# A change to a kernel

A Trainium2 kernel in raw Bass. Each change is traced through the code before it is run; then its result is given, and at the end why.

## The inputs

From the reference program:

~~~python
D_MODEL = 1024
BATCH = 1
SEQ = 1024
DEPTH = 1
DEC_BATCH = 8
DEC_SEQ = 1
PAST_LEN = 2048
PAGE_SIZE = 128
N_HEADS = 8
HEAD_DIM = 64
N_KV_HEADS = 2
GROUP = N_HEADS // N_KV_HEADS
ROT_DIM = HEAD_DIM // 4
ROPE_THETA = 500000.0
CMP_BLOCK = 32
CMP_STRIDE = 16
CMP_HIDDEN = 64
SEL_BLOCK = 64
N_SEL = 16
SEL_FORCE = 1.0e6
WINDOW = 512
Q_BLOCK = 128
D_RNN = D_MODEL
RNN_BLOCKS = 8
RNN_BW = D_RNN // RNN_BLOCKS
CONV_W = 4
RG_C = 8.0
N_EXPERTS = 64
TOP_K = 6
D_EXPERT = 256
D_SHARED = 256
ROUTED_SCALE = 2.5
MOE_BLOCK = 128
DN_ALPHA = (2.0 * DEPTH) ** 0.25
DN_BETA = (8.0 * DEPTH) ** -0.25
LN_EPS = 1e-5
Q_WIDTH = N_HEADS * HEAD_DIM
KV_WIDTH = 2 * N_KV_HEADS * HEAD_DIM
IN_SPLITS = (Q_WIDTH, KV_WIDTH, KV_WIDTH, KV_WIDTH, 3 * N_HEADS, D_RNN, D_RNN, D_MODEL, D_MODEL)
N_IN = sum(IN_SPLITS)
F32 = jnp.float32
kernel_name = 'hybrid_nsa_rglru_moe_deepnorm_step'
~~~

The reference program's inputs, by name, type and shape:

~~~text
x_prompt: float32 [1, 1024, 1024]
x_sample: float32 [8, 1, 1024]
cache_cmp_kv: float32 [1, 160, 128, 2, 2, 64]
cache_sel_kv: float32 [1, 160, 128, 2, 2, 64]
cache_win_kv: float32 [1, 8, 512, 2, 2, 64]
state_conv: float32 [1, 8, 3, 1024]
state_rnn: float32 [1, 8, 1024]
page_table: int32 [8, 16]
w_in: float32 [1, 1024, 5400]
conv_w: float32 [1, 4, 1024]
conv_b: float32 [1, 1024]
w_rg_a: float32 [1, 8, 128, 128]
b_rg_a: float32 [1, 1024]
w_rg_i: float32 [1, 8, 128, 128]
b_rg_i: float32 [1, 1024]
lru_lambda: float32 [1, 1024]
cmp_pos_k: float32 [1, 32, 64]
cmp_pos_v: float32 [1, 32, 64]
w_cmp_k1: float32 [1, 32, 64, 64]
w_cmp_k2: float32 [1, 64, 64]
w_cmp_v1: float32 [1, 32, 64, 64]
w_cmp_v2: float32 [1, 64, 64]
w_branch_attn: float32 [1, 512, 1024]
w_branch_rnn: float32 [1, 1024, 1024]
w_out: float32 [1, 1024, 1024]
ln1_g: float32 [1, 1024]
ln1_b: float32 [1, 1024]
w_router: float32 [1, 1024, 64]
router_bias: float32 [1, 64]
w_exp_gate: float32 [1, 64, 1024, 256]
w_exp_up: float32 [1, 64, 1024, 256]
w_exp_down: float32 [1, 64, 256, 1024]
w_sh_gate: float32 [1, 1024, 256]
w_sh_up: float32 [1, 1024, 256]
w_sh_down: float32 [1, 256, 1024]
ln2_g: float32 [1, 1024]
ln2_b: float32 [1, 1024]
~~~

## The kernel

This version passes the check below. Parts that the changes do not touch are left out, as marked.

~~~python
from contextlib import ExitStack
import numpy as np
import concourse.bass as bass
from concourse import mybir
F32 = mybir.dt.float32
I32 = mybir.dt.int32
U32 = mybir.dt.uint32
ALU = mybir.AluOpType
ACT = mybir.ActivationFunctionType
AX = mybir.AxisListType.X
P = 128
D = 1024
KT = D // P
SEQ = 1024
BD = 8
NTOK = SEQ + BD
NT = SEQ // P + 1
# ... lines 18 to 30 left out
CH = NTOK // 3
# ... lines 32 to 77 left out
class Engine:
    def __init__(self, eng, chain, met, others):
        self.eng, self.chain, self.met, self.others = eng, chain, met, others
        self.count, self.last, self.meets = {}, None, 0
    def do(self, ins, sem=None):
        sem = self.chain if sem is None else sem
        ins.then_inc(sem, 1)
        self.count[sem.name] = self.count.get(sem.name, 0) + 1
        self.last = (sem, self.count[sem.name])
    def settle(self):
        if self.last:
            self.eng.wait_ge(*self.last)
    def step(self, ins, sem=None):
# ... lines 91 to 100 left out
def attention_plan():
    units, per, qk, rel = [], {}, 0, 0
    G, lo = 0, 0
    for i in range(7, -1, -1):
        units.append(dict(i=i, kind="c", n=2, group=None, after=None))
        for j in range(4):
# ... lines 107 to 111 left out
            for p, (kind, c, t0, n) in enumerate(parts):
                u = dict(i=i, j=j, kind=kind, chunk=c, t0=t0, n=n, group=G, last=p == len(parts) - 1)
# ... lines 114 to 125 left out
UNITS = attention_plan()
NU = len(UNITS)
LAG = 6
def counts(first):
    at, n = [], 0
    for u in UNITS:
# ... lines 132 to 134 left out
CHUNKED = [u["kind"] != "c" and u["last"] and u["i"] >= 4 for u in UNITS]
N_MX = counts(lambda u: 1)
REL = {k: sum(CHUNKED[:k + 1]) for k in range(NU)}
N_COEF = counts(lambda u: 1 if u["kind"] == "c" else u["last"])
N_PT = counts(lambda u: 1 if u["kind"] == "c" else 2)
N_PT1 = counts(lambda u: u["kind"] != "c")
def last_of(k):
    while UNITS[k]["kind"] != "c" and not UNITS[k]["last"]:
        k += 1
    return k
def build(nc, a, o, x1_dram, y_dram):
    ctx = ExitStack()
    with ctx:
        arena = ctx.enter_context(nc.sbuf_tensor("arena", [P, 52736], F32))
        PS = ctx.enter_context(nc.psum_tensor("PS", [P, 8, 512], F32))
        names = {}
        def sem(name):
            if name not in names:
                names[name] = ctx.enter_context(nc.semaphore(name))
            return names[name]
# ... lines 155 to 173 left out
        xT = at(4000, KT, NTOK)
        AT = at(12256, 4, NTOK)
# ... lines 176 to 186 left out
        kvT = at(33200, 2, NTOK)
        kvraw = at(35264, NT, 3 * KV)
        qT = at(42176, 4, NTOK)
        qrT = at(46304, 4, NTOK)
# ... lines 191 to 237 left out
        assert 34744 + 508 <= 33200 + NTOK + SEQ
# ... lines 239 to 256 left out
        RT = at(EB, KT, NTOK)
        mT = at(EB + 8256, KT, NTOK)
# ... lines 259 to 261 left out
        xc = at(E0 + 1060, NTOK)
        gg = at(E0 + 2092, 2, NTOK)
        rr, aa, th, ii, vv, hs = (at(E0 + 4156 + k * NTOK, NTOK) for k in range(6))
# ... lines 265 to 271 left out
        sg = at(E0 + 8256, 2, NTOK)
        m1 = at(E0 + 8256 + 2064, NTOK)
        x1T = at(4000, KT, NTOK)
# ... lines 275 to 279 left out
        assert E0 == 30784 and E0 + 8256 + 3 * NTOK <= 42400
# ... lines 281 to 284 left out
        shT = at(21472, 2, NTOK)
        sil = at(41088, NTOK)
# ... lines 287 to 346 left out
        tokT_ready = sem("tokT_ready")
# ... lines 348 to 355 left out
        scale_done = sem("scale_done")
        pt_done = sem("pt_done")
        pt_ev = [sem("pt_ev0"), sem("pt_ev1")]
# ... lines 359 to 362 left out
        for name in ("gu_mm", "gu_free", "wex", "wexd", "xg", "xgT_mm", "xgT_ev", "yd", "ix", "pg"):
# ... lines 364 to 384 left out
        GP = [slice(0, 64), slice(64, 128)]
# ... lines 386 to 390 left out
        before = {n: 2 * NT + 3 * (2 + n // 2) + n + (1 if n % 2 == 0 else 3) for n in range(8)}
# ... lines 392 to 401 left out
        for b, (kind, _) in enumerate(stream):
            filled[b % RING] += 32 if kind == "wa" else 16
# ... lines 404 to 408 left out
        def _(sp):
# ... lines 410 to 430 left out
            for kv in range(2):
                w1 = a["w1k" if kv == 0 else "w1v"].rearrange("(m p q) d f -> q m d p f", m=2, p=8, q=2)
                for q in range(2):
                    for m in range(2):
                        sp.dma_start(W1[GP[q], kv, :, m * 64:m * 64 + 64], w1[q, m]).then_inc(s_w1, 16)
# ... lines 436 to 470 left out
            for b, (kind, c0) in enumerate(stream):
# ... lines 472 to 476 left out
                if kind == "wa":
                    for g in range(2):
                        sp.dma_start(ring[GP[g], s, 0:4, :],
                                     a["w_branch_attn"].rearrange("(g j d) n -> g d j n", g=2, j=4)[g, :, :, c0:c0 + P]).then_inc(s_ring[s], 16)
                else:
                    w = a["w_in"] if kind == "in" else a["w_branch_rnn"]
                    sp.dma_start(ring[:, s, :, :], w[:, c0:c0 + P].rearrange("(k p) n -> p k n", p=P)).then_inc(s_ring[s], 16)
# ... lines 484 to 543 left out
            ytok = y_dram.rearrange("b p d -> (b p) d")[0:NTOK * 8, :].rearrange("(t k) d -> t k d", k=8)
# ... lines 545 to 565 left out
        def _(pe):
            E = Engine(pe, sem("pe_chain"), met[0], met[1:])
            mm = nc.tensor.matmul
# ... lines 569 to 585 left out
            def turn_tile(m, groups):
                t = ORDER[m]
                n = rows_of(t)
                for g3 in groups:
# ... lines 590 to 605 left out
                    turned_into.append([(tokT_ready, E.count[tok_turned.name])])
            def project_cmp(t, k):
                return mm(PS[:, t % 4, 0:KV + 24], xT[:, k, t * P:(t + 1) * P], wta[:, k, :], start=k == 0, stop=k == KT - 1)
            def project_sample():
                strips = [(0, 0, wtb, 0, 256), (1, 0, wtb, 256, 512), (2, 0, wtb, 512, 896), (3, 0, wtb, 896, 1024), (3, 128, wta, 0, 280)]
                for k in range(KT):
                    for q, at_, w, c0, c1 in strips:
                        ins = mm(PS[32 * q:32 * q + BD, 5, at_:at_ + c1 - c0], xT[:, k, SEQ:NTOK], w[:, k, c0:c1], start=k == 0 and at_ == 0, stop=k == KT - 1, skip_group_check=True)
# ... lines 614 to 624 left out
            def cmp_hidden():
                pe.wait_ge(sem("ct_a"), 8)
                pe.wait_ge(sem("ct_d"), 8)
                for kv in range(2):
                    for p in range(8):
                        ins = mm(PS[:, 4, kv * 132:(kv + 1) * 132], W1[:, kv, p, :],
                                 hTp[:, p, 2 * kv:2 * kv + 2, :].rearrange("p g n -> p (g n)"), start=p == 0, stop=p == 7)
                E.do(ins, cmp_mm)
            def cmp_out():
                pe.wait_ge(cmp_ev, 1)
                for g in range(2):
                    mm(PS[GP[g], 5, 0:63], W2[0:64, 0, :], gh[0:64, g, :], start=True, stop=True)
                for g in range(2):
                    ins = mm(PS[g * 64:g * 64 + 63, 5, 256 + g * 64:256 + g * 64 + 64], gh[0:64, 2 + g, :], W2[0:64, 1, :], start=True, stop=True)
# ... lines 639 to 641 left out
            pe.wait_ge(s_wta, 48)
            for t in range(NT - 1):
                pe.wait_ge(xT_ready, 2 * t + 2)
                if t >= 4:
                    pe.wait_ge(cmpc_ev, t - 3)
                for k in range(KT):
                    ins = project_cmp(t, k)
                    if k == 3 and t:
                        turn_x(t + 1)
                E.do(ins, cmpc_mm)
                if t == 0:
                    turn_x(1)
            pe.wait_ge(xT_ready, 2 * NT)
            pe.wait_ge(s_wtb, 2 * KT * 16)
            E.do(project_sample(), tok_mm)
            pe.wait_ge(cmpc_ev, NT - 1)
            for j in range(NT - 1):
                t = ORDER[j + 1]
                if j >= 2:
                    pe.wait_ge(tok_ev, j)
                for c in range(2):
                    for k in range(KT):
                        ins = mm(PS[:, 2 * (j % 2) + c, :], xT[:, k, t * P:(t + 1) * P], wtb[:, k, c * 512:(c + 1) * 512], start=k == 0, stop=k == KT - 1)
                        if (c, k) == (0, 1) and j == 6:
                            cmp_hidden()
                        if (c, k) == (0, 1) and j == 7:
                            cmp_out()
                        if (c, k) in ((0, 3), (0, 7), (1, 3)):
                            turn_tile(j, ({(0, 3): 0, (0, 7): 1, (1, 3): 2}[c, k],))
                        if (c, k) in ((0, 5), (1, 5)) and j in CT_AT:
                            cmp_turn(CT_AT[j] + c)
                E.do(ins, tok_mm)
            def scores(k):
                u = UNITS[k]
                i, b = u["i"], 2 * (k % 2)
                q = slice(i * P, (i + 1) * P)
                if k == 0:
                    pe.wait_ge(cmp_ev, 2)
                    pe.wait_ge(tokT_ready, 3 * NT - 3)
                    pe.wait_ge(tok_ev, NT - 1)
                if k == 1:
                    pe.wait_ge(tok_ev, NT)
                if k >= 2:
                    pe.wait_ge(exp_done, k - 1)
                if u["kind"] == "c":
                    for j in range(4):
                        for g in range(2):
                            ins = mm(PS[:, b + g, j * 64:j * 64 + 63], qT[GP[g], j, q], kcp[GP[g], :], start=True, stop=True)
                else:
                    col = 0 if u["kind"] == "s" else 1
                    c0, n = u["t0"] * P, u["n"] * P
                    for g in range(2):
                        ins = mm(PS[:, b + g, 0:n], qrT[GP[g], u["j"], q], kvT[GP[g], col, c0:c0 + n], start=True, stop=True)
                E.do(ins, qk_done)
            def turn_probs(k):
                u = UNITS[k]
                pe.wait_ge(scale_done, k + 1)
                if k:
                    pe.wait_ge(pt_ev[0], k)
                if u["kind"] == "c":
                    for j in range(4):
                        src = kvraw[:, 1 + 4 * (u["i"] % 2) + j, 0:P]
                        ins = turn(PS[:, 4, j * P:(j + 1) * P], src, P)
                    E.do(ins, pt_done)
                else:
                    for g in range(2):
                        if g and N_PT1[k] > 1:
                            pe.wait_ge(pt_ev[1], N_PT1[k] - 1)
                        for c in range(u["n"]):
                            ins = turn(PS[:, 4 + g, c * P:(c + 1) * P], probs(u)[:, g, c, :], P)
                        E.do(ins, pt_done)
            def values(k):
                u = UNITS[k]
                i, bank = u["i"], 6 + u["i"] % 2
                pe.wait_ge(pt_ev[0], k + 1)
                if u["kind"] == "c":
                    if i <= 5:
                        pe.wait_ge(o_ev, 6 - i)
                    ins = mm(PS[:, bank, :], vcp[:, :], PTs[:, k % 2, 0, :], start=True, stop=False, skip_group_check=True)
                else:
                    pe.wait_ge(pt_ev[1], N_PT1[k])
                    c0 = 384 if u["kind"] == "s" else 640
                    j = u["j"]
                    for c in range(u["n"]):
                        for g in range(2):
                            ins = mm(PS[GP[g], bank, j * P:(j + 1) * P], kvtok(u["t0"] + c)[:, c0 + g * 64:c0 + g * 64 + 64],
                                     PTs[:, k % 2, g, c * P:(c + 1) * P], start=False, stop=u["last"] and c == u["n"] - 1, skip_group_check=True)
                E.do(ins, pv_done)
            for k in range(NU + LAG + 1):
                if k == 2:
                    pe.wait_ge(tokT_ready, 3 * NT - 2)
                if k < NU:
                    scores(k)
                if k == 0:
                    turn_tile(NT - 1, (2,))
                if k == 4:
                    turn_tile(NT - 1, (0, 1))
                if k == LAG:
                    pe.wait_ge(tokT_ready, 3 * NT)
                if 0 <= k - LAG < NU:
                    turn_probs(k - LAG)
                if 0 <= k - LAG - 1:
                    values(k - LAG - 1)
            E.arrive()
            def ct_bank(key):
                n = ct_at[key]
                if n >= 3:
                    pe.wait_ge(sem("ct_a"), PC + n - 2)
                    pe.wait_ge(sem("ct_d"), PC + n - 2)
                if n == 2:
                    pe.wait_ge(o_ev, 8)
                return CT_BANKS[n % 3]
            def ct_taken(key):
                pe.wait_ge(sem("ct_a"), PC + ct_at[key] + 1)
                pe.wait_ge(sem("ct_d"), PC + ct_at[key] + 1)
            def pv(b, probs, v, first=False, last=False):
                r = 32 * (b % 4)
                return mm(PS[r:r + 8, 7, (b // 4) * P:(b // 4 + 1) * P], probs, v, start=first, stop=last, skip_group_check=True)
            def window_turn(b):
                if b == 0:
                    pe.wait_ge(sem("win_in"), 16 * BD)
                bank = ct_bank(("w", b))
                for t in range(4):
                    ins = turn(PS[:, bank, t * P:(t + 1) * P], wKV[:, b, t, 0:P], P)
                E.do(ins, sem("ct_done"))
            def window_scores(b):
                ct_taken(("w", b))
                if b == 0:
                    pe.wait_ge(sem("dve_met"), 1)
                ins = mm(PS[0:64, 1, :], qz[:, 1, b, :], wkT[:, b % 2, :], start=b == 0, stop=b == BD - 1)
                E.do(ins, sem("dk_used"))
            def own_scores():
                for c, col in ((510, 1), (511, 0)):
                    for b in range(BD):
                        ins = mm(PS[0:64, 7, c:c + 1], qz[:, 1, b, :], kvT[:, col, SEQ + b:SEQ + b + 1], start=b == 0, stop=b == BD - 1)
                E.do(ins, sem("ds_done"))
            def own_values(slot, cols, first):
                for b in range(BD):
                    probs = pself[0:8, 2, b * 8:b * 8 + 8] if slot else sm_self[0:8, b * 8:b * 8 + 8]
                    ins = pv(b, probs, kvtok(8)[0:BD, cols:cols + P], first=first and b < 4)
                return ins
            def cmp_turn(b):
                W = WIN_AT.get(b - 1, ())
                if b < 2:
                    pe.wait_ge(sem(f"pg{b}"), 16)
                else:
                    pe.wait_ge(sem(f"pg{b % 2}"), 16 * (b // 2 + 1))
                for u in range(8):
                    h, q = u // 2, u % 2
                    bank = ct_bank(("c", b, u))
                    for c in range(4):
# ... lines 793 to 800 left out
            def cmp_hidden(b):
# ... lines 802 to 804 left out
                for kv in range(2):
                    for p in range(8):
                        ins = mm(PS[:, 2 + b % 2, kv * 256:(kv + 1) * 256], W1[:, kv, p, :], hTc[b % 2][:, p, kv, :], start=p == 0, stop=p == 7)
                E.do(ins, sem("dh_done"))
            def cmp_out(b):
# ... lines 810 to 812 left out
                for g in range(2):
                    mm(PS[GP[g], 4, 0:127], W2[0:64, 0, :], ghs[0:64, g, :], start=True, stop=True)
                for g in range(2):
                    ins = mm(PS[0:127, 4, 256 + g * 64:256 + g * 64 + 64], ghs[0:64, 2 + g, :], W2[0:64, 1, :], start=True, stop=True)
# ... lines 817 to 868 left out
            def sel_scores(m):
# ... lines 870 to 873 left out
                E.do(mm(PS[0:64, c, :], qz[:, 1, b, :], kvT4[:, m % 4, :], start=b == 0, stop=b == BD - 1), sem("dk2_used"))
            def cmp_scores():
                pe.wait_ge(sem("dkc_ev"), BD)
                for b in range(BD):
                    ins = mm(PS[0:64, 4, 0:127], qz[:, 0, b, :], kcs[:, b, :], start=b == 0, stop=b == BD - 1)
# ... lines 879 to 884 left out
            for m in range(SEL_U + 2):
                if m < SEL_U:
                    sel_turn(m)
                if m >= 2:
# ... lines 889 to 894 left out
                    if s == GROUP:
                        pe.wait_ge(sem("dp_ready"), 2)
                        E.do(mm(PS[0:64, 4, 0:127], const("group", 64), Pc[0:64, :], start=True, stop=True), sem("ds_done"))
# ... lines 898 to 903 left out
            def product(b, bank, rhs, kts):
                w = early[b] if b < 2 else ring[:, b % RING]
                pe.wait_ge(s_ring[b % RING], due[b])
                for c in range(3):
                    for k in range(kts):
                        ins = mm(PS[:, bank + c, 0:CH], w[:, k, :], rhs[:, k, c * CH:(c + 1) * CH], start=k == 0, stop=k == kts - 1)
# ... lines 910 to 933 left out
            for h4 in range(2):
                for t in range(NPG):
                    for b in range(4 * h4, 4 * h4 + 4):
# ... lines 937 to 942 left out
                        ins = pv(b, PTb[:, t, b * 8:b * 8 + 8], v, last=t == NPG - 1)
# ... lines 944 to 950 left out
            for n in range(KT):
# ... lines 952 to 961 left out
                for c in range(3):
                    ins = mm(PS[:, c, 0:CH], wra[:, n, :], xc[:, c * CH:(c + 1) * CH], start=True, stop=True)
                E.do(ins, sem("r_mm"))
                pe.wait_ge(sem("g_ev"), n + 1)
                for c in range(3):
                    ins = mm(PS[:, 3 + c, 0:CH], wri[:, n, :], xc[:, c * CH:(c + 1) * CH], start=True, stop=True)
# ... lines 968 to 1002 left out
            def logits(m):
# ... lines 1004 to 1010 left out
                for k in range(KT):
                    ins = mm(PS[0:n, 6 + m % 2, 0:NE], x1T[:, k, t * P:t * P + n], wrt[:, k, :], start=k == 0, stop=k == KT - 1)
                E.do(ins, sem("lg_mm"))
            def shared(hb, banks, w, c, k0=0, k1=KT):
                for k in range(k0, k1):
                    ins = mm(PS[:, banks[c], 0:CH], w[:, k, hb * P:(hb + 1) * P], x1T[:, k, c * CH:(c + 1) * CH], start=k == 0, stop=k == KT - 1)
                if c == 2:
                    E.do(ins, sem("sh_mm"))
            for k in range(KT):
                if k == KT - 1:
                    pe.wait_ge(sem("mg_done"), 2 * KT)
                for q in range(4):
                    ins = mm(PS[32 * q:32 * q + BD, 0, 0:256], mT[:, k, SEQ:NTOK], wout[:, k, q * 256:(q + 1) * 256], start=k == 0, stop=k == KT - 1, skip_group_check=True)
            E.do(ins, sem("mix_mm"))
            for m in range(1, NT):
# ... lines 1026 to 1028 left out
                for c in range(2):
                    for k in range(KT):
                        ins = mm(PS[:, 2 * (m % 2) + c, :], mT[:, k, t * P:(t + 1) * P], wout[:, k, c * 512:(c + 1) * 512], start=k == 0, stop=k == KT - 1)
# ... lines 1032 to 1047 left out
            def per_tile(bank, lhs):
                M2 = Mm.rearrange("p t e -> p (t e)")
                mm(PS[:, bank, :], lhs, M2[:, 0:512], start=True, stop=True)
                E.do(mm(PS[:, bank + 1, 0:NE], lhs, M2[:, 512:576], start=True, stop=True), sem("table_mm"))
            def hot(t):
                n = rows_of(t)
                pe.wait_ge(sem("hot_done"), t + 1)
                for k in range(TOPK):
                    ins = mm(PS[:, 6, 0:P], at_row[0:n, t % 2, k, :], at_blk[0:n, t % 2, k, :], start=t == 0 and k == 0, stop=t == NT - 1 and k == TOPK - 1)
                E.do(ins, sem("hot_mm"))
            def shared_down(t):
# ... lines 1059 to 1061 left out
                for c in range(2):
                    for hb in range(2):
                        ins = mm(PS[0:n, 2 * (t % 2) + c, :], shT[:, hb, t * P:t * P + n], wsd[:, hb, c * 512:(c + 1) * 512], start=hb == 0, stop=hb == 1)
# ... lines 1065 to 1068 left out
            per_tile(6, const("before"))
# ... lines 1070 to 1104 left out
            def gate_up(s, k0, k1):
                for k in range(k0, k1):
                    ins = mm(PS[:, 2 + s, :].rearrange("p (h n) -> p h n", h=2), xgT[:, s, k, :], wex[:, :, s, k, :], start=k == 0, stop=k == KT - 1)
# ... lines 1108 to 1113 left out
            def down(s, c):
                for k in range(2):
                    ins = mm(PS[:, 4 + 2 * s + c, :], hT[:, s, k, :], wexd[:, s, k, c * 512:(c + 1) * 512], start=k == 0, stop=k == 1)
# ... lines 1117 to 1143 left out
            for m, t in enumerate(TAIL):
# ... lines 1145 to 1149 left out
                for c in range(2):
                    for k in range(VK, TOPK):
                        ins = mm(PS[0:n, 4 + 2 * (m % 2) + c, :], dg[0:n, m % 2, k - VK, 0:n], ygs[m % 4][0:n, k, c * 512:(c + 1) * 512],
# ... lines 1153 to 1155 left out
        def _(act):
# ... lines 1157 to 1170 left out
            def tok_T(m, groups):
                t = ORDER[m]
                n = rows_of(t)
                for g3 in groups:
                    act.wait_ge(tok_turned, E.count.get(tokT_ready.name, 0) + 1)
                    k = 4 if g3 < 2 else 2
                    E.do(fn((qT, qrT, kvT)[g3][:, :, t * P:t * P + n],
                            PS[:, take_bank(), :].rearrange("p (k c) -> p k c", k=4)[:, 0:k, 0:n], ACT.Copy,
                            scale=SCALE if g3 < 2 else 1.0), tokT_ready)
            def cmp_T(n):
# ... lines 1181 to 1183 left out
                for pp in range(2):
                    ins = copy(hTp[GP[q], 2 * h + pp, 0::2, :], PS[0:64, bank, :].rearrange("p (a b c) -> p a b c", a=2, b=2)[:, pp, :, 0:66])
# ... lines 1186 to 1226 left out
            def exps(k):
                u = UNITS[k]
                b = 2 * (k % 2)
                act.wait_ge(mx_done, k + 1)
                if u["kind"] == "c":
                    if u["i"] <= 5:
                        act.wait_ge(pt_done, N_PT[[v["i"] for v in UNITS].index(u["i"] + 2)])
# ... lines 1234 to 1238 left out
                h, kd = u["group"] % 2, "sw".index(u["kind"])
# ... lines 1240 to 1242 left out
            def falls(k):
                h = UNITS[k]["group"] % 2
                act.wait_ge(rel_done, REL[k])
                E.do(fn(fall[:, h], part[:, h], ACT.Exp), fall_done)
            for k in range(NU + LAG):
                if k >= LAG:
                    act.wait_ge(pt_done, N_PT[k - LAG] - (UNITS[k - LAG]["kind"] != "c"))
                    if k >= LAG + 2:
                        act.wait_ge(pv_done, k - LAG - 1)
                    w = 512 if UNITS[k - LAG]["kind"] == "c" else UNITS[k - LAG]["n"] * P
                    E.do(copy(PTs[:, (k - LAG) % 2, 0, 0:w], PS[:, 4, 0:w]), pt_ev[0])
# ... lines 1254 to 1257 left out
                if k < NU:
# ... lines 1259 to 1265 left out
            def cmp_take(b, u):
# ... lines 1267 to 1271 left out
                E.do(copy(hTc[b % 2][GP[q], 2 * h:2 * h + 2, :, 0:P], PS[0:64, CT_BANKS[n % 3], :].rearrange("p (a b c) -> p a b c", a=2, b=2)), sem("ct_a"))
# ... lines 1273 to 1419 left out
            for hb in range(2):
# ... lines 1421 to 1424 left out
                E.do(fn(sil[:, 2 * CH:NTOK], PS[:, 1, 0:CH], ACT.Silu), sem("sil_done"))
# ... lines 1426 to 1431 left out
            def act_turn(i, first):
# ... lines 1433 to 1437 left out
                for s in range(2):
                    act.wait_ge(sem("y_mm"), 2 * i + s + 3)
                    if not first:
                        act.wait_ge(sem(f"yd{s}"), 16 * i)
# ... lines 1442 to 1469 left out
        def _(dve):
# ... lines 1471 to 1493 left out
            def rope_queries(m):
                t = ORDER[m]
                n = rows_of(t)
                if m >= 2:
                    dve.wait_ge(tok_turned, 3 * (m - 1))
                E.step(V.tensor_copy(qrtok[0:n, m % 2, :], qtok[0:n, m % 2, :]))
                q3 = qtok[0:n, m % 2, :].rearrange("p (h d) -> p h d", h=NH)
                r3 = qrtok[0:n, m % 2, :].rearrange("p (h d) -> p h d", h=NH)
                tm = [rt[0:n, k, :].rearrange("p (h c) -> p h c", h=8) for k in range(4)]
                c3, s3 = (v[0:n, t:t + 1, :].broadcast_to([n, 8, 8]) for v in (cosv, sinv))
                rope(q3[:, :, 0:8], q3[:, :, 8:16], r3[:, :, 0:8], r3[:, :, 8:16], c3, s3, tm)
                E.step(tt(r3[:, :, 8:16], tm[2], tm[3], ALU.add), rope_done)
            def cmp_T(n):
                h, q = n // 2, n % 2
                dve.wait_ge(sem("ct_done"), n + 1)
                for pp in range(2):
                    ins = V.tensor_copy(hTp[GP[q], 2 * h + pp, 1::2, :], PS[64:128, ct_bank[n], :].rearrange("p (a b c) -> p a b c", a=2, b=2)[:, pp, :, 0:66])
                    E.do(ins, sem("ct_d") if pp else None)
            E.step(V.memset(vcp[:, :], 0.0))
            for m in range(NT - 1):
                rope_keys(m)
                rope_queries(m)
# ... lines 1516 to 1528 left out
            def maxima(k):
                u = UNITS[k]
                i, b = u["i"], 2 * (k % 2)
                dve.wait_ge(qk_done, k + 1)
                if u["kind"] == "c":
                    S = PS[:, b:b + 2, 0:256].rearrange("p g (j c) -> p g j c", c=64)[:, :, :, 0:63]
                    m = negc[:, i % 2]
                    E.step(tt(S, S, const("cmpm")[:, i * 63:(i + 1) * 63].unsqueeze(1).unsqueeze(1).broadcast_to([P, 2, 4, 63]), ALU.add))
                    E.step(V.tensor_reduce(m, S, AX, ALU.max, negate=True))
                    E.step(ts(m, m, 1e28, None, ALU.min))
                    E.do(tt(S, S, m.unsqueeze(3).broadcast_to([P, 2, 4, 63]), ALU.add), mx_done)
                    return
                n = u["n"] * P
                S = PS[:, b:b + 2, 0:n]
                if u["kind"] == "w" and i >= 4 and u["chunk"] == 0:
                    E.step(tt(S[:, :, 0:P], S[:, :, 0:P], const("edge").unsqueeze(1).broadcast_to([P, 2, P]), ALU.add))
                if u["t0"] + u["n"] == i + 1:
                    E.step(tt(S[:, :, n - P:n], S[:, :, n - P:n], const("diag").unsqueeze(1).broadcast_to([P, 2, P]), ALU.add))
                h, kd = u["group"] % 2, "sw".index(u["kind"])
                E.do(V.tensor_reduce(negm[:, h, kd, u["chunk"], :], S, AX, ALU.max, negate=True), mx_done)
                if CHUNKED[k]:
                    E.settle()
                    E.step(tt(top[:, h], negm[:, h, :, 0, :], negm[:, h, :, 1, :], ALU.min))
                    E.do(tt(part[:, h], top[:, h].unsqueeze(2).broadcast_to([P, 2, 2, 2]), negm[:, h], ALU.subtract), rel_done)
            def coefs(k):
                u = UNITS[k]
                i = u["i"]
                g4 = gate[:, i, :].rearrange("p (g j c) -> p c g j", g=2, j=4)
                dve.wait_ge(exp_done, k + 1)
                if u["kind"] == "c":
                    v, pc = coefc[:, i % 2], cmp_probs(i)[:, :, :, 0:63]
                    E.step(V.tensor_reduce(v, pc, AX, ALU.add))
                    E.step(ts(v, v, 1e-30, None, ALU.max))
                    E.step(V.reciprocal(v, v))
                    E.do(tt(v, v, g4[:, 0], ALU.mult), coef_done)
                    return
                h = u["group"] % 2
                ga = g4[:, 1:3, :, u["j"]]
                if u["group"] >= 2:
                    dve.wait_ge(scale_done, max(m for m in range(NU) if UNITS[m]["group"] == u["group"] - 2) + 1)
                if i >= 4:
                    dve.wait_ge(fall_done, REL[k])
                    E.step(tt(part[:, h], fall[:, h], sums[:, h], ALU.mult))
                    E.step(tt(tot[:, h], part[:, h, :, 0, :], part[:, h, :, 1, :], ALU.add))
                    E.step(V.reciprocal(tot[:, h], tot[:, h]))
                    E.step(tt(tot[:, h], tot[:, h], ga, ALU.mult))
                    E.do(tt(coef[:, h], fall[:, h], tot[:, h].unsqueeze(2).broadcast_to([P, 2, 2, 2]), ALU.mult), coef_done)
                else:
                    E.step(V.reciprocal(tot[:, h], sums[:, h, :, 0, :]))
                    E.do(tt(coef[:, h, :, 0, :], tot[:, h], ga, ALU.mult), coef_done)
            def block_out(i):
                dve.wait_ge(pv_done, max(k for k in range(NU) if UNITS[k]["i"] == i) + 1)
                E.do(V.tensor_copy(AT[:, :, i * P:(i + 1) * P], PS[:, 6 + i % 2, :].rearrange("p (j q) -> p j q", j=4)), o_ev)
            for k in range(NU + LAG + 3):
                if k < NU:
                    maxima(k)
                if k == 1:
                    rope_queries(NT - 1)
                if 1 <= k <= NU and (UNITS[k - 1]["kind"] == "c" or UNITS[k - 1]["last"]):
                    coefs(k - 1)
                if 0 <= k - LAG < NU and UNITS[k - LAG]["kind"] != "c":
                    u = UNITS[k - LAG]
                    dve.wait_ge(pt_done, N_PT[k - LAG])
                    if k >= LAG + 2:
                        dve.wait_ge(pv_done, k - LAG - 1)
                    w = u["n"] * P
                    E.do(V.tensor_copy(PTs[:, (k - LAG) % 2, 1, 0:w], PS[:, 5, 0:w]), pt_ev[1])
                if 0 <= k - LAG - 2 < NU and (k - LAG - 1 == NU or UNITS[k - LAG - 1]["kind"] == "c"):
                    block_out(UNITS[k - LAG - 2]["i"])
            g3 = gate[0:BD, NT - 1, :].rearrange("p (h c) -> p h c", c=3)
            E.step(V.tensor_copy(rt[0:BD, 0, 0:8], g3[:, :, 0]))
            E.step(V.tensor_copy(rt[0:BD, 1, 0:16].rearrange("p (h c) -> p h c", c=2), g3[:, :, 1:3]))
            E.do(V.tensor_copy(g3[:, :, 0:2], rt[0:BD, 1, 0:16].rearrange("p (h c) -> p h c", c=2)))
            E.step(V.tensor_copy(g3[:, :, 2], rt[0:BD, 0, 0:8]))
            E.step(V.memset(qz.rearrange("p a b c -> p (a b c)"), 0.0))
            for r, src in ((0, qT), (1, qrT)):
                for g in range(2):
                    v = qz[GP[g], r, :, :].rearrange("p b c -> p (b c)")
                    for j in range(4):
                        E.do(V.tensor_copy(v[:, 4 * g + j::72], src[GP[g], j, SEQ:NTOK]))
            E.arrive()
            def softmax_in(n, slot):
                E.step(V.reduce_max(sm[0:64, slot, 0:1], SS[0:64, 0:n], AX))
                E.step(ts(sm[0:64, slot, 1:2], sm[0:64, slot, 0:1], -1.0, None, ALU.mult), sem("dmx_done"))
            def inverse(slot):
                dve.wait_ge(sem("dexp_done"), slot + 1)
                E.step(V.reciprocal(sm[0:64, slot, 3:4], sm[0:64, slot, 2:3]))
            def cmp_take(b, u):
                n = ct_at["c", b, u]
                h, q = u // 2, u % 2
                dve.wait_ge(sem("ct_done"), PC + n + 1)
                if u == 0 and b >= 2:
                    dve.wait_ge(sem("dh_done"), b - 1)
                E.do(V.tensor_copy(hTc[b % 2][GP[q], 2 * h:2 * h + 2, :, P:2 * P], PS[64:128, CT_BANKS[n % 3], :].rearrange("p (a b c) -> p a b c", a=2, b=2)), sem("ct_d"))
            def window_take(b):
                n = ct_at["w", b]
                dve.wait_ge(sem("ct_done"), PC + n + 1)
                if b >= 2:
                    dve.wait_ge(sem("dk_used"), b - 1)
                E.do(V.tensor_copy(wkT[64:128, b % 2, :], PS[64:128, CT_BANKS[n % 3], :]), sem("ct_d"))
            def hidden_sum(b):
                dve.wait_ge(sem("sbx_done"), 1 + b + 1)
                if b:
                    dve.wait_ge(sem("dg_done"), b)
                E.do(tt(hid[0:64, :, :], PS[0:64, 2 + b % 2, :].rearrange("p (a b) -> p a b", a=4)[:, :, 0:127], sbx[0:64, :, 1:P], ALU.add), sem("hid_add"))
            for u in range(8):
                cmp_take(0, u)
            for b in range(1, BD):
                for u in range(8):
                    cmp_take(b, u)
                    if window_seq(b, u) is not None:
                        window_take(window_seq(b, u))
                    if u == 3 and b >= 2:
                        hidden_sum(b - 2)
                    if u == 1 and b == 6:
                        dve.wait_ge(sem("gsel_in"), 16)
                        inverse(0)
# ... lines 1646 to 1736 left out
            def decode_out():
                dve.wait_ge(sem("dt_done"), SEL_U + 4)
                for g in range(2):
                    src = PS[GP[g], 6, 0:2 * P].rearrange("p (s q r) -> p r s q", s=2, q=4)[:, 4 * g:4 * g + 4, :, :]
                    E.step(V.tensor_copy(AT[GP[g], :, SEQ:NTOK].rearrange("p j (s q) -> p j s q", s=2), src))
            for n in range(KT):
# ... lines 1743 to 1748 left out
                E.step(ts(xc[:, SEQ:NTOK], ucs[:, :, 0], cw(0), vec[:, n, 36:37], ALU.mult, ALU.add))
                for k in range(1, 4):
                    E.do(stt(xc[:, 0:SEQ], ucb[:, k:k + SEQ], cw(k), xc[:, 0:SEQ], ALU.mult, ALU.add))
                    E.step(stt(xc[:, SEQ:NTOK], ucs[:, :, k], cw(k), xc[:, SEQ:NTOK], ALU.mult, ALU.add))
# ... lines 1753 to 1766 left out
                E.step(tt(hs[:, SEQ:NTOK], aa[:, SEQ:NTOK], vec[:, n, 24:32], ALU.mult))
                E.step(tt(hs[:, SEQ:NTOK], hs[:, SEQ:NTOK], ii[:, SEQ:NTOK], ALU.add))
                E.do(V.tensor_copy(stg[:, 11:20], hs[:, SEQ - 1:NTOK]))
# ... lines 1770 to 1848 left out
            def hidden(hb):
# ... lines 1850 to 1852 left out
                E.step(tt(shT[:, hb, 2 * CH:NTOK], PS[:, 0, 0:CH], sil[:, 2 * CH:NTOK], ALU.mult), sem("shT_done"))
# ... lines 1854 to 1905 left out
            def dve_turn(i, first):
# ... lines 1907 to 1909 left out
                for s in range(2):
                    dve.wait_ge(sem("y_mm"), 2 * i + s + 3)
                    if not first:
                        dve.wait_ge(sem(f"yd{s}"), 16 * i)
# ... lines 1914 to 1946 left out
        def _(pool):
# ... lines 1948 to 1955 left out
            for k, u in enumerate(UNITS):
                pool.wait_ge(coef_done, N_COEF[last_of(k)])
                if u["kind"] == "c":
                    pc = cmp_probs(u["i"])[:, :, :, 0:63]
                    G.tensor_tensor(pc, pc, coefc[:, u["i"] % 2].unsqueeze(3).broadcast_to([P, 2, 4, 63]), ALU.mult).then_inc(scale_done, 1)
                else:
                    h, kd = u["group"] % 2, "sw".index(u["kind"])
# ... lines 1963 to 1965 left out
                    ins.then_inc(scale_done, 1)
# ... lines 1967 to 1972 left out
                pages(cmp_page[b % 2], a["cmp"], b, sem(f"pg{b % 2}"))
            pool.wait_ge(sem("dk_used"), BD + 1)
            pages(sel_page[0], a["sel"], 0, sem("sg0"))
            pages(sel_page[1], a["sel"], 1, sem("sg1"))
            for b in range(2, 4):
                pool.wait_ge(sem("ct_done"), PC + ct_at["c", b + 4, 7] + 1)
                pages(sel_page[b], a["sel"], b, sem(f"pg{b % 2}"))
            for b in range(4, 6):
                pool.wait_ge(sem("dh_done"), b + 3)
                pool.wait_ge(sem(f"pg{b % 2}"), 80)
                pages(sel_page[b], a["sel"], b, sem(f"pg{b % 2}"))
            pool.wait_ge(sem("sg0"), 16)
            pool.wait_ge(sem("dkc_done"), BD)
            for t0, t1, r in hold0:
                ins = G.tensor_copy(r, sel_page[0][:, t0:t1, P:2 * P])
            ins.then_inc(sem("held"), 1)
            pool.wait_ge(sem("held"), 1)
            pool.wait_ge(sem("dt_done"), 4)
            pages(sel_page[6], a["sel"], 6, sem("sg0"))
            pool.wait_ge(sem("sg1"), 16)
            pool.wait_ge(sem("dk_used"), BD + 2)
            G.tensor_copy(hold1, sel_page[1][:, :, P:2 * P]).then_inc(sem("held"), 1)
            pool.wait_ge(sem("held"), 2)
            pool.wait_ge(sem("dt_done"), 8)
            pages(sel_page[7], a["sel"], 7, sem("sg1"))
            pool.wait_ge(sem("mix_mm"), NT)
            G.memset(xg.rearrange("p a b -> p (a b)"), 0.0).then_inc(sem("held"), 1)
            pool.wait_ge(sem("held"), 3)
            pool.wait_ge(sem("table_step"), 4)
            pool.wait_ge(sem("x1_out"), 16 * NT)
            turns = pool.value_load(nblk[0:1, 0:1], min_val=33, max_val=NBLK // 2)
            yrows = y_dram.rearrange("b p d -> (b p) d")
            def rows_in(i, s, n, first):
                if not first:
                    pool.wait_ge(sem("xgT_mm1"), i * 2 + s - 1)
                G.tensor_tensor(pause[:, 0:1], izero[:, 0:1], izero[:, 0:1], ALU.add)
                G.tensor_tensor(idxs[:, s:s + 1], tokall[:, bass.ds(i * 2 + s, 1)], izero[:, 0:1], ALU.add).then_inc(sem(f"ix{s}"), 1)
                pool.wait_ge(sem(f"ix{s}"), n)
                G.tensor_tensor(pause[:, 1:2], izero[:, 0:1], izero[:, 0:1], ALU.add)
                G.indirect_dma_start(out=xg[:, s, :], out_offset=None, in_=x1_dram,
                                     in_offset=bass.IndirectOffsetOnAxis(ap=idxs[:, s:s + 1], axis=0),
                                     bounds_check=NTOK - 1, oob_is_err=False).then_inc(sem(f"xg{s}"), 16)
            def rows_out(i, s, n):
                pool.wait_ge(sem("y_ev"), i * 2 + s + 3)
                pool.wait_ge(sem("y_ev2"), i * 2 + s + 3)
                G.tensor_tensor(pause[:, 0:1], izero[:, 0:1], izero[:, 0:1], ALU.add)
                G.tensor_tensor(dsts[:, s:s + 1], slotall[:, bass.ds(i * 2 + s, 1)], izero[:, 0:1], ALU.add).then_inc(sem(f"ix{s}"), 1)
                pool.wait_ge(sem(f"ix{s}"), n)
                G.tensor_tensor(pause[:, 1:2], izero[:, 0:1], izero[:, 0:1], ALU.add)
                G.indirect_dma_start(out=yrows, out_offset=bass.IndirectOffsetOnAxis(ap=dsts[:, s:s + 1], axis=0),
                                     in_=ysb[:, s, :], in_offset=None,
                                     bounds_check=NTOK * 8 - 1, oob_is_err=False).then_inc(sem(f"yd{s}"), 16)
            for s in range(2):
                rows_in(0, s, 1, True)
            with pool.Fori(0, NBLK // 2) as i:
                with pool.If(i < turns):
                    for s in range(2):
                        rows_in(i + 1, s, i * 2 + 2, False)
                    for s in range(2):
                        rows_out(i, s, i * 2 + 3)
_OUTS = [("y_p", (SEQ, D), (1, SEQ, D)), ("y_s", (BD, D), (BD, 1, D)),
         ("cmp_p", (SEQ, KV), (1, 1, SEQ, 2, 2, HD)), ("cmp_s", (BD, KV), (1, BD, 1, 2, 2, HD)),
         ("sel_p", (SEQ, KV), (1, 1, SEQ, 2, 2, HD)), ("sel_s", (BD, KV), (1, BD, 1, 2, 2, HD)),
         ("win_p", (WINDOW, KV), (1, 1, WINDOW, 2, 2, HD)), ("win_s", (BD, WINDOW, KV), (1, BD, WINDOW, 2, 2, HD)),
         ("conv_p", (3, D), (1, 1, 3, D)), ("conv_s", (BD, 3, D), (1, BD, 3, D)),
         ("rnn_p", (1, D), (1, 1, D)), ("rnn_s", (BD, D), (1, BD, D))]
def kernel(**inputs):
    import numpy as _np
    import concourse.bacc as _bacc
    from concourse import mybir as _mybir
    from concourse.bass_utils import run_bass_kernel_spmd as _run
    v = {k: _np.asarray(x) for k, x in inputs.items()}
    shaped = {
        "x_prompt": v["x_prompt"].reshape(SEQ, D), "x_sample": v["x_sample"].reshape(BD, D),
        "cmp": v["cache_cmp_kv"].reshape(NPOOL, PAGE, KV), "sel": v["cache_sel_kv"].reshape(NPOOL, PAGE, KV),
        "win": v["cache_win_kv"].reshape(BD, WINDOW, KV), "state_conv": v["state_conv"].reshape(BD, 3, D),
        "state_rnn": v["state_rnn"].reshape(BD, D), "page_table": v["page_table"],
        "w1k": v["w_cmp_k1"].reshape(32, HD, HD), "w1v": v["w_cmp_v1"].reshape(32, HD, HD),
        "w2k": v["w_cmp_k2"].reshape(HD, HD), "w2v": v["w_cmp_v2"].reshape(HD, HD),
        "posk": v["cmp_pos_k"].reshape(32, HD), "posv": v["cmp_pos_v"].reshape(32, HD),
        "consts": CONSTS,
    }
    for name in ("w_in", "conv_w", "w_rg_a", "w_rg_i", "w_branch_attn", "w_branch_rnn", "w_out", "w_router",
                 "w_exp_gate", "w_exp_up", "w_exp_down", "w_sh_gate", "w_sh_up", "w_sh_down"):
        shaped[name] = v[name][0]
    for name in ("conv_b", "b_rg_a", "b_rg_i", "lru_lambda", "ln1_g", "ln1_b", "router_bias", "ln2_g", "ln2_b"):
        shaped[name] = v[name].reshape(1, -1)
    nc = _bacc.Bacc("TRN2", target_bir_lowering=False, num_devices=1)
    arrays, a, o = {}, {}, {}
    for name, x in shaped.items():
        x = _np.ascontiguousarray(x)
        arrays[f"in_{name}"] = x
        a[name] = nc.dram_tensor(f"in_{name}", x.shape, _mybir.dt.from_np(x.dtype), kind="ExternalInput").ap()
    for name, shape, _ in _OUTS:
        o[name] = nc.dram_tensor(f"out_{name}", shape, _mybir.dt.float32, kind="ExternalOutput").ap()
    x1_dram = nc.dram_tensor("x1_rows", (NTOK, D), _mybir.dt.float32, kind="Internal").ap()
    y_dram = nc.dram_tensor("expert_rows", (NBLK, P, D), _mybir.dt.float32, kind="Internal").ap()
    build(nc, a, o, x1_dram, y_dram)
    r = _run(nc, [arrays], core_ids=[0])
    return tuple(r.results[0][f"out_{name}"].reshape(final) for name, _, final in _OUTS)
~~~

## The check

Each version is built for the chip and then run in the instruction-level simulator with its race detector on. The run must end, and the outputs must be finite and agree with the reference within bounds. A version can fail by a data race, a semaphore race, a deadlock, NaN or inf, wrong values, a read of memory that it has not written, or a refusal by the build. The simulator fills memory that was never written with NaN and refuses most reads of bytes that still belong to an earlier tile.

## Change 1, to the kernel above

~~~diff
--- before.py
+++ after.py
@@ -2021,7 +2021,7 @@
                 G.tensor_tensor(pause[:, 1:2], izero[:, 0:1], izero[:, 0:1], ALU.add)
                 G.indirect_dma_start(out=yrows, out_offset=bass.IndirectOffsetOnAxis(ap=dsts[:, s:s + 1], axis=0),
                                      in_=ysb[:, s, :], in_offset=None,
-                                     bounds_check=NTOK * 8 - 1, oob_is_err=False).then_inc(sem(f"yd{s}"), 16)
+                                     bounds_check=NTOK * 8 - 1, oob_is_err=False, compute_op=ALU.add).then_inc(sem(f"yd{s}"), 16)
             for s in range(2):
                 rows_in(0, s, 1, True)
             with pool.Fori(0, NBLK // 2) as i:
~~~

### Trace

1. The diff has one hunk, in `rows_out(i, s, n)` on the Pool queue. The indirect scatter from `ysb[:, s, :]` to `yrows` gains `compute_op=ALU.add`. The destination is `y_dram` viewed as `(NBLK*P, D)` rows, indexed by `dsts[:, s:s + 1]`. The semaphore `yd{s}` and its increment of 16, the bounds, the shapes and the indices stay as they were.

2. What the operand alters. Before, each in-bounds row of `yrows` was overwritten with a row of `ysb`. After, the DMA reads the destination row, adds the row of `ysb`, and writes the sum. The destination becomes a read operand as well as a written one.

3. Is the form legal for its engine? The line is `G.indirect_dma_start(...)`, and G issues on Pool, the software descriptor path. The Trainium skill's DMA page ties per-element accumulate to that path and speaks of indirect scatter with accumulate-add as an existing form. The source `ysb` is in SBUF and the destination in DRAM; no transpose is involved. The dtype of `y_dram` is float32 by `kernel`; that of `ysb` is in a left-out line, but the diff does not alter it. `oob_is_err=False` with `bounds_check=NTOK * 8 - 1` = 1032*8 - 1 = 8255 stays. No printed line makes the build refuse it.

4. Who writes the bytes of `y_dram` before the first add? In `kernel`: `y_dram = _nc.dram_tensor("expert_rows", (NBLK, P, D), ..., kind="Internal")` (there named `nc`). It is internal, so no host array fills it. Printed uses are `ytok = y_dram.rearrange(...)[0:NTOK * 8, :]` on the sync queue, viewed as `(t k) d -> t k d` with k=8, and `yrows` here. The first is shaped as the source of the per-token gather: `ygs[m % 4][0:n, k, c * 512:...]` feeds the final sum with `k` up to TOPK. Could `ytok` instead carry a zero fill? Lines 545 to 565 are left out. The overwriting scatter needed no prior fill, since each (token, k) slot is written by one expert row. A fill would have to reach rows `t*8 + k` for 1032 tokens, and no printed line does it: `G.memset(xg..., 0.0)` fills `xg` in SBUF only, the gather target.

5. First trip by hand. `rows_in(0, 0, 1, True)` and `rows_in(0, 1, 1, True)` precede the loop. With i = 0 and s = 0, `rows_out` waits `y_ev >= 3` and `y_ev2 >= 3`, writes `dsts[:, 0:1]` from `slotall` column 0, waits `ix0 >= 3`, then scatters. The in-bounds rows of `yrows` receive old + `ysb`. The old bytes were never written, and the simulator fills never-written memory with NaN, so NaN + y = NaN is the written row, unless the read itself is refused as one of unwritten memory.

6. Middle and last trips. At i = 16 and s = 1 the indices are other slots, `slotall` column 33. Each (token, k) has its own slot, so the add again lands on a first-touched row. The last active trip, `turns - 1`, does the same; `turns` is at least 33. Every routed row is therefore an add onto unwritten bytes, not merely one row.

7. Does ordering bring in a race? The skill warns that an accumulate beside another access of the same bytes can lose writes. Two scatters, `yd0` and `yd1`, may be in flight together. Their in-bounds slots are distinct if each slot belongs to one block; padding rows are meant to be out of bounds. A detector that judges whole DRAM ranges would already have faced two overlapping writes here before the change; whether it treats an added destination read differently is not shown. This is a possible fault, ranked below step 5.

8. Semaphores: the increment remains 16 per DMA on the same `yd{s}`. The waits `wait_ge(sem(f"yd{s}"), 16 * i)` in `act_turn` and `dve_turn` meet the same counts. Nothing here hangs.

9. Which face shows first? The poisoned rows flow through the `ytok` reads into `ygs`, then through the matmul with `dg` into PSUM and the final outputs `y_p` and `y_s`. If the simulator treats the accumulate's destination read as plain data, the first sign is NaN in the DMA's result or on the way out. A refusal of the unwritten read is the alternative face of the same fault. Since the stated behaviour for unwritten memory is a NaN fill, while the stated refusal concerns bytes of an earlier tile, the NaN face is the likelier.

10. Forecast: the change should fail on every schedule, because the first scatter adds onto internal DRAM that no printed line initialises. NaN is expected to appear in the expert rows and reach the outputs; a report of an uninitialised read is second, a race third.

Verdict before the run: it produces NaN or inf (chance of passing: 5 in 100).

### Result

The version produced NaN or inf.

~~~text
NonfiniteError: expert_rows has 49152 nan elements, 100%
~~~

## Trying a fix

Steps 4 and 5 found it: `expert_rows` is `y_dram`, and its 49152 NaN elements, 48 rows of `D` = 1024, are unwritten destinations read by the add. A repair must land zeros on rows 0 to 8255 before the first scatter; `xg`, just cleared, is a source.

~~~diff
--- before.py
+++ after.py
@@ -1999,4 +1999,8 @@
             G.memset(xg.rearrange("p a b -> p (a b)"), 0.0).then_inc(sem("held"), 1)
             pool.wait_ge(sem("held"), 3)
+            nfill = NTOK * 8 // (2 * P) + 1
+            for b in range(nfill):
+                G.dma_start(y_dram[2 * b:2 * b + 2, :, :].rearrange("b p d -> p b d"), xg[:, :, :]).then_inc(sem("sg0"), 16)
+            pool.wait_ge(sem("sg0"), 32 + 16 * nfill)
             pool.wait_ge(sem("table_step"), 4)
             pool.wait_ge(sem("x1_out"), 16 * NT)
~~~

The 33 fills cover 8448 rows, past row 8255, and land before a gather overwrites `xg` or a scatter adds. They reuse `sg0`, because no semaphore is left; its two `pages` calls likely give 32, so Pool waits for 560, and the `mix_mm` wait likely places the fills after every reader of `sg0`. A wrong base count would hang or pass early; adds in flight under `yd0` and `yd1` could be reported as a race. A pass is still likelier. Chance of passing: 78 in 100.

The patched version passed the check.

The run confirms that zeros before the first scatter suffice in the simulator; the patched version was not run on a chip. It cures the fault and keeps the add, but holds the first gathers behind the fills.

"read by the add" is unproven: a later read fits 48 rows too. "rows 0 to 8255" is likely wider than needed: `TOP_K` is 6, so two of eight slots per token seem to stay unused, though the lines that fill `slotall` are left out. The `sg0` count, its readers and "no semaphore is left" rest on left-out lines.

## Why change 1 failed

An accumulating store needs a defined value in each destination row that it reaches. The DMA page of the Trainium skill says that the accumulate reads its destination and writes it later. Before the change the scatter never consulted the old bytes, and that alone protected the rows.

A chip would be harmed too: whatever lay in the internal DRAM buffer would be added to each expert row.

The trace in hindsight. Steps 4 and 5 decided it. Step 5 left a refused read open and step 9 ranked it second; the message settles that as NaN, in `expert_rows` itself rather than in an output. Step 4 rested on left-out lines for any zero fill, and the pass with a fill added bears it out. Step 7 left open a race between the two scatters; the patched version keeps both adds, with no new wait between them, and no race was reported. That speaks for single rows: over whole ranges the two scatters would overlap.

To carry over. When a DMA store gains an accumulate operand, find who wrote the destination bytes before its first use; a row of an internal DRAM buffer whose only earlier writer was the store that now accumulates has no valid starting value.
